# A change to a kernel

A Trainium2 kernel in Tile for eight cores. Each change is traced through the code before it is run; then its result is given, and at the end why.

## The inputs

From the reference program:

~~~python
D_MODEL = 1024
BATCH = 1
SEQ = 1024
DEPTH = 1
HEAD_DIM = 64
DILATIONS = (1, 4, 16)
KEYS_PER_QUERY = 128
WINDOWS = tuple(KEYS_PER_QUERY * d for d in DILATIONS)
N_GROUPS = len(DILATIONS)
HEADS_PER_GROUP = 4
ATT_HEADS = N_GROUPS * HEADS_PER_GROUP
ATT_WIDTH = ATT_HEADS * HEAD_DIM
ATT_OUT_WIDTH = HEADS_PER_GROUP * HEAD_DIM
QUERY_BLOCK = 64
N_BUCKETS = 32
MAX_DISTANCE = WINDOWS[-1]
RWKV_HEADS = D_MODEL // HEAD_DIM
RWKV_WIDTH = RWKV_HEADS * HEAD_DIM
DECAY_LORA = 64
ICLR_LORA = 64
GATE_LORA = 128
RWKV_COLS = 3 * RWKV_WIDTH + DECAY_LORA + ICLR_LORA + GATE_LORA
N_BRANCHES = 2
IN_COLS = 3 * ATT_WIDTH + RWKV_COLS + N_BRANCHES * D_MODEL
D_FF = 4 * D_MODEL
NORM_EPS = 1e-6
LN_X_EPS = 64e-5
L2_EPS = 1e-12
kernel_name = "hybrid_dilated_attn_rwkv7_gated_block"
_drawn_inputs = setup_float32
def setup_float32(seed: int = 0) -> dict:
    key = jax.random.key(0)
    ks = jax.random.split(key, 32)
    L = DEPTH
    nrm = lambda k, shape, scale: jax.random.normal(k, shape, jnp.float32) * scale
    gain = lambda k, shape: 1.0 + 0.05 * jax.random.normal(k, shape, jnp.float32)
    return {
        "x": nrm(ks[0], (BATCH, SEQ, D_MODEL), 1.0),
        "rel_bias": nrm(ks[1], (N_BUCKETS, ATT_HEADS), 0.2),
        "norm_mix_pre": gain(ks[2], (L, D_MODEL)),
        "norm_mix_post": gain(ks[3], (L, D_MODEL)),
        "norm_ffn_pre": gain(ks[4], (L, D_MODEL)),
        "norm_ffn_post": gain(ks[5], (L, D_MODEL)),
        "w_in": nrm(ks[6], (L, D_MODEL, IN_COLS), D_MODEL ** -0.5),
        "b_gate": nrm(ks[7], (L, N_BRANCHES * D_MODEL), 0.02),
        "shift_mu": jax.random.uniform(ks[8], (L, RWKV_COLS), jnp.float32),
        "w0": jax.random.uniform(ks[9], (L, RWKV_WIDTH), jnp.float32, -6.0, 1.0),
        "w_w2": nrm(ks[10], (L, DECAY_LORA, RWKV_WIDTH), 0.1 * DECAY_LORA ** -0.5),
        "a0": nrm(ks[11], (L, RWKV_WIDTH), 0.1),
        "w_a2": nrm(ks[12], (L, ICLR_LORA, RWKV_WIDTH), 0.5 * ICLR_LORA ** -0.5),
        "w_g2": nrm(ks[13], (L, GATE_LORA, RWKV_WIDTH), GATE_LORA ** -0.5),
        "k_k": 0.85 + 0.05 * jax.random.normal(ks[14], (L, RWKV_WIDTH), jnp.float32),
        "k_a": gain(ks[15], (L, RWKV_WIDTH)),
        "r_k": nrm(ks[16], (L, RWKV_HEADS, HEAD_DIM), 0.1),
        "ln_x_w": gain(ks[17], (L, RWKV_WIDTH)),
        "ln_x_b": nrm(ks[18], (L, RWKV_WIDTH), 0.02),
        "w_att_branch": nrm(ks[19], (L, ATT_OUT_WIDTH, D_MODEL), ATT_OUT_WIDTH ** -0.5),
        "w_rwkv_branch": nrm(ks[20], (L, RWKV_WIDTH, D_MODEL), RWKV_WIDTH ** -0.5),
        "w_out": nrm(ks[21], (L, D_MODEL, D_MODEL), D_MODEL ** -0.5),
        "w_ffn1": nrm(ks[22], (L, D_MODEL, D_FF), D_MODEL ** -0.5),
        "w_ffn2": nrm(ks[23], (L, D_FF, D_MODEL), D_FF ** -0.5),
    }
def setup_float32(seed=0):
    import zlib
    import numpy as np
    out = dict(_drawn_inputs(seed))
    spreads = {}
    factors = {'b_gate': 8.0, 'w_w2': 8.0, 'ln_x_b': 4.038}
    for name, (base, spread) in spreads.items():
        noise = np.random.default_rng([zlib.crc32(name.encode()), seed]).standard_normal(out[name].shape)
        drawn = base * np.exp(spread * noise) if base else spread * noise
        out[name] = __import__('jax').numpy.asarray(drawn.astype(out[name].dtype))
    for name, factor in factors.items():
        out[name] = (out[name] * factor).astype(out[name].dtype)
    return out
def setup_inputs():
    return {k: jnp.asarray(v).astype(jnp.bfloat16) for k, v in setup_float32(0).items()}
~~~

## The kernel

This version passes the check below. Parts that the changes do not touch are left out, as marked.

~~~python
import math
import ml_dtypes
import numpy as np
import concourse.bass as bass
from concourse import mybir
BF = mybir.dt.bfloat16
F32 = mybir.dt.float32
ACTF = mybir.ActivationFunctionType
ALU = mybir.AluOpType
AX = mybir.AxisListType
GROUPS = [list(range(8))]
C8 = ("core_a", "core_b", "hbm")
NEG = -1.0e30
DILS = (1, 4, 16)
STARTS = [0, 1, 2, 3, 4, 5, 6, 7, 8, 9, 10, 11, 12, 13, 14, 15, 16, 22, 30, 40, 54, 73, 99,
          134, 182, 246, 332, 450, 609, 825, 1117, 1513]
LVEC = (1280, 384, 384)
def input_shard_spec():
    return {
        "w0": (None, C8),
        "a0": (None, C8),
        "w_w2": (None, None, C8),
# ... lines 23 to 35 left out
    def lvl(b):
        return (((r // (2 * b)) == (c // (2 * b))) & ((r // b) % 2 == 0) & ((c // b) % 2 == 1)).astype(np.float32)
    def lvl_t(b):
        return (((r // (2 * b)) == (c // (2 * b))) & ((r // b) % 2 == 1) & ((c // b) % 2 == 0)).astype(np.float32)
    same = (i[:, None] // 64) == (i[None, :] // 64)
# ... lines 41 to 74 left out
def kernel(tc, ins, outs):
    nc = tc.nc
    pe, act, dve, pool, sp = nc.tensor, nc.scalar, nc.vector, nc.gpsimd, nc.sync
    PS = bass.MemoryType.PSUM
# ... lines 79 to 83 left out
    bias_dram = nc.dram_tensor("bias_vecs", [1, sum(LVEC)], BF)
    from contextlib import ExitStack
    with ExitStack() as ctx:
        cp = ctx.enter_context(tc.tile_pool(name="const", bufs=1))
        wp = ctx.enter_context(tc.tile_pool(name="wbig", bufs=4, side="right"))
        psa = ctx.enter_context(tc.tile_pool(name="psa", bufs=2, space=PS))
        psb = ctx.enter_context(tc.tile_pool(name="psb", bufs=3, space=PS))
        psc = ctx.enter_context(tc.tile_pool(name="psc", bufs=1, space=PS))
        def A():
            return psa.tile([128, 1024], F32, name="pa", tag="pa")
        def B(dt=F32):
            return psb.tile([128, 512] if dt is F32 else [128, 1024], dt, name="pb", tag="pb")
        p2 = ctx.enter_context(ExitStack())
        pp = p2.enter_context(tc.tile_pool(name="rw", bufs=1))
        p1 = ctx.enter_context(ExitStack())
        rp = p1.enter_context(tc.tile_pool(name="prep", bufs=1, side="right"))
        xp = p2.enter_context(tc.tile_pool(name="proj", bufs=1))
        p0 = ExitStack()
        x0 = p0.enter_context(tc.tile_pool(name="xload", bufs=1))
        def coll(*pairs):
            outs_ = [p[0] for p in pairs]
            with tc.collective(replica_groups=GROUPS, shared_outs=outs_, sems=1) as cc:
                (rsem,) = cc.sems
                inc = 0
                for o, i, kw in pairs:
                    inc += cc.remote_dma_broadcast_einops(o, i, remote_sem=rsem, **kw)
                cc.wait_inc(rsem, inc, acquire=outs_)
        warm = cp.tile([128, 128], BF, name="warm")
        pool.memset(warm[:], 0.0)
        mhalf = cp.tile([128, 16], F32, name="mhalf")
        pool.memset(mhalf[:], -0.5)
        pw = cp.tile([128, 1], F32, name="pw")
        pool.memset(pw[:], 1.0)
        pool.tensor_tensor(pw[:], pw[:], mhalf[:, 0:1], ALU.pow)
        wps = psb.tile([128, 512], F32, name="pb", tag="pb")
        for _ in range(40):
            pe.matmul(wps[:, 0:128], warm[:], warm[:], start=True, stop=True)
        lnb10 = cp.tile([128, 1], F32, name="lnb10")
        pool.memset(lnb10[:], 10.0 * math.log(2.0))
        rstm = rp.tile([128, 512], BF, name="rstm")
        pool.memset(rstm[:], 1.0)
        pool.memset(rstm[:].rearrange("p (c t) -> p c t", t=64)[:, :, 0:1], 0.0)
        EL = rp.tile([128, 16, 66], BF, name="EL")
        pool.memset(EL[:, :, 0:1], 1.0)
        NCC = 4 * 128 + 11 * 64 + 8
        cst = cp.tile([128, NCC], BF, name="cst")
        sp.dma_start(out=cst[:, 0:128], in_=c_const[:, 0:128])
        prow1 = cp.tile([8, 128], BF, name="prow1")
        pool.dma_start(out=prow1[:], in_=ins["norm_mix_pre"][0, :].rearrange("(a b) -> a b", a=8))
        xt = [x0.tile([128, 1024], BF, name=f"x{n}") for n in range(8)]
# ... lines 134 to 137 left out
        GC = R0 + 3328
        prow = cp.tile([28, 128], BF, name="prow")
# ... lines 140 to 150 left out
        wl = xp.tile([128, 8, 256], BF, name="wl")
        sp.dma_start(out=wl[:], in_=w_in[0, :, R0 + 3072:R0 + 3328].rearrange("(k p) c -> p k c", p=128))
        sp.dma_start(out=cst[:, 128:], in_=c_const[:, 128:])
        wr = xp.tile([128, 3, 8, 128], BF, name="wr")
        for j in (1, 0, 2):
            sp.dma_start(out=wr[:, j], in_=w_in[0, :, bass.ds(pid * 128 + R0 + j * 1024, 128)].rearrange("(k p) c -> p k c", p=128))
        relb = cp.tile([33, 3], BF, name="relb")
# ... lines 158 to 160 left out
        oh = [x0.tile([33, 1024], BF, name="oh0", tag="oh", bufs=1), x0.tile([33, 1024], BF, name="oh1", tag="oh1", bufs=1)]
# ... lines 162 to 165 left out
        def K(i):
            return cst[:, 512 + i * 64:512 + (i + 1) * 64]
# ... lines 168 to 172 left out
        wlo2 = cp.tile([128, 128], BF, name="wlo2")
        sp.dma_start(out=wlo2[0:64, :], in_=ins["w_w2"][0, :, :])
        sp.dma_start(out=wlo2[64:128, :], in_=ins["w_a2"][0, :, :])
        wg2 = cp.tile([128, 128], BF, name="wg2")
        sp.dma_start(out=wg2[:], in_=ins["w_g2"][0, :, :])
        wg = xp.tile([128, 8, 256], BF, name="wg")
        sp.dma_start(out=wg[:], in_=w_in[0, :, bass.ds(pid * 256 + GC, 256)].rearrange("(k p) c -> p k c", p=128))
        AORD = [(0, 0), (0, 1), (0, 2), (1, 1), (1, 2), (1, 0), (2, 1), (2, 2), (2, 0)]
        wa = xp.tile([128, 8, 576], BF, name="wa")
# ... lines 182 to 184 left out
        lnwb = cp.tile([128, 2, 128], BF, name="lnwb")
# ... lines 186 to 188 left out
        def wtile(pl, src, kk):
            t = pl.tile([128, kk, 4096 // kk], BF, name="wb", tag="wb")
            sp.dma_start(out=t[:], in_=src.rearrange("(k p) c -> p k c", p=128))
            return t
# ... lines 193 to 197 left out
        def wload(pl, n):
            for _ in range(n):
                wts.append(wtile(pl, *wsrc[len(wts)]))
        ssq = cp.tile([128, 9], F32, name="ssq")
        rst = cp.tile([128, 9], F32, name="rst")
        def rsq(dst, src, n, eps):
            pool.tensor_scalar(dst, src, 1.0 / 1024, eps, ALU.mult, ALU.add)
            pool.tensor_tensor(dst, dst, mhalf[:, 0:n], ALU.pow)
        hT = xp.tile([128, 8, 1024], BF, name="hT")
        diag = x0.tile([128, 8, 128], BF, name="diag")
        lnw_ = cp.tile([128, 1], F32, name="lnwarm")
# ... lines 209 to 211 left out
        gmix = cp.tile([128, 8], F32, name="gmix")
        dve.tensor_copy(gmix[:], pt1[:, 0:8])
        for _ in range(44):
# ... lines 215 to 225 left out
        def evac_scaled(i, out, in_, scale_ap):
            if i % 2 == 0:
                act.activation(out, in_, ACTF.Copy, scale=scale_ap)
            else:
                dve.tensor_scalar(out, in_, scale_ap, None, ALU.mult)
# ... lines 231 to 240 left out
        par_t = cp.tile([128, 28], F32, name="par_t")
        dve.tensor_copy(par_t[:], pt[:, 0:28])
        omu = cp.tile([128, 5], F32, name="omu")
        dve.tensor_scalar(omu[:], par_t[:, 0:5], -1.0, 1.0, ALU.mult, ALU.add)
        hb = cp.tile([128, 2], F32, name="hb")
        dve.tensor_scalar(hb[:], par_t[:, 5:7], 0.5, None, ALU.mult)
        hbg = cp.tile([128, 2], F32, name="hbg")
        dve.tensor_scalar(hbg[:], par_t[:, 26:28], 0.5, None, ALU.mult)
        kac = cp.tile([128, 2], F32, name="kac")
# ... lines 250 to 252 left out
        hrk = cp.tile([128, 2], BF, name="hrk")
        dve.tensor_scalar(hrk[:], hind, par_t[:, 9:10], None, ALU.mult)
        HT = [slice(0, 512), slice(512, 1024)]
        def shift(src, mi, out, hf):
            o = out if out.shape[1] == 512 else out[:, HT[hf]]
            f1 = rp.tile([128, 512], BF, name="f1", tag="f1", bufs=3)
            act.activation(f1[:], src[hf], ACTF.Copy, scale=omu[:, mi:mi + 1])
            dve.scalar_tensor_tensor(o[:, 1:512], src[hf][:, 0:511], par_t[:, mi:mi + 1], f1[:, 1:512], ALU.mult, ALU.add)
            if hf == 0:
                pool.tensor_copy(o[:, 0:1], f1[:, 0:1])
            else:
                dve.scalar_tensor_tensor(o[:, 0:1], src[0][:, 511:512], par_t[:, mi:mi + 1], f1[:, 0:1], ALU.mult, ALU.add)
        def proj(w):
            ts = [A()[:, 0:512], B()[:]]
            for nf in range(2):
                for k in range(8):
                    pe.matmul(ts[nf], w[:, k], hT[:, k, HT[nf]], start=(k == 0), stop=(k == 7))
            return ts
        def T2(name):
            return rp.tile([128, 1024], BF, name=name)
        def tmp(name, dt=BF):
            return rp.tile([128, 512] if dt is BF else [128, 1024], dt, name=name, tag="tmp" if dt is BF else "tmpf", bufs=11 if dt is BF else 3)
        kx, vx = T2("kx"), T2("vx")
        hs = range(2)
        AR = pp.tile([128, 8, 2, 128], BF, name="AR")
        EmL, ta, btl, ktl, rk, sg = T2("EmL"), T2("ta"), T2("btl"), T2("ktl"), T2("rk"), T2("sg")
        eLC = pp.tile([128, 16], F32, name="eLC")
# ... lines 280 to 290 left out
        for hf in hs:
            ss = psc.tile([128, 512], F32, name="pc", tag="pc")
# ... lines 293 to 301 left out
        for i, parts in enumerate((((0, 0, 512), (0, 512, 512)), ((0, 0, 256), (1, 256, 256), (1, 512, 128), (2, 640, 384)))):
            bvec = x0.tile([1, 1024], BF, name="bvec", tag="bvec", bufs=2)
            for nf in range(2):
                ps = psc.tile([128, 512], F32, name="pc", tag="pc")
# ... lines 306 to 328 left out
        for hf in hs:
# ... lines 330 to 339 left out
            def ar(i):
                return AR[:, bs, i, :].rearrange("p b (c t) -> p b c t", t=64)
            def b3(ap):
                return ap.rearrange("p (b c t) -> p b c t", c=2, t=64)
            def el(off):
                return EL[:].rearrange("p (b c) t -> p b c t", c=2)[:, bs, :, off:off + 64]
# ... lines 346 to 354 left out
        v1 = rp.tile([128, 1024], BF, name="v1")
# ... lines 356 to 358 left out
        lsend = rp.tile([128, 128], BF, name="lsend")
        p0.close()
        p3 = p2.enter_context(tc.tile_pool(name="units", bufs=1))
        bt12 = {}
        def bt0_load(r, a):
            t = pp.tile([128, 640], BF, name="bt0", tag="bt0", bufs=4)
            n0 = 512 + 128 * a
            sp.dma_start(out=t[:, 0:n0], in_=bass.AP(bias_dram, 131 - 128 * a - 2 * r, [[4, 128], [1, n0]]))
            return t
        for a in range(2):
            n1 = 128 + 128 * a
            t = pp.tile([128, 2, n1], BF, name=f"bt12_{a}")
# ... lines 371 to 375 left out
        def hown(k):
            return hT[:, k, :].rearrange("p (i r q) -> p r i q", r=2, q=2)[:, :, :, bass.ds(par, 1)]
        def attn_proj(c0, m, scale, name):
            ps = A()
            for k in range(8):
                pe.matmul(ps[0:m, 0:512].rearrange("p (r i) -> p r i", r=2), wa[:, k, c0:c0 + m], hown(k)[:, :, :, 0], start=(k == 0), stop=(k == 7))
            ts = []
            for i, sc in enumerate(scale):
                t = pp.tile([64, 512], BF, name=f"{name}{i}")
                act.activation(t[:], ps[64 * i:64 * i + 64, 0:512], ACTF.Copy, scale=sc)
                ts.append(t)
            return ts
        q0, q1 = attn_proj(0, 128, (0.125, 0.125), "t1")
        q2, k1 = attn_proj(128, 128, (0.125, 1.0), "t2")
        def U(name):
            return p3.tile([128, 16, 64], BF, name=name, tag="u", bufs=14)
        def K4(name, shape, dt=BF):
            return p3.tile(shape, dt, name=name, tag="k4", bufs=4)
        H = [slice(0, 64), slice(64, 128)]
        def m2(mask2, n):
            return mask2.rearrange("p (a c) -> p a c", a=1).broadcast_to([128, n, mask2.shape[1]])
        def uv(t, h):
            return t[:].rearrange("p (b h) c -> p b h c", h=2)[:, :, h, :]
        def v3(ap, n):
            return ap.rearrange("p (b c) -> p b c", b=n)
        btl_b = lambda b: btl[:, b * 128:(b + 1) * 128]
        ktl_b = lambda b: ktl[:, b * 128:(b + 1) * 128]
        QB = [range(0, 4), range(4, 8)]
        QS = [slice(0, 4), slice(4, 8)]
        QU = [slice(0, 8), slice(8, 16)]
        Nm, T_, TT_, RB = U("Nm"), U("T_"), U("TT_"), U("RB")
        Bt = K4("Bt", [128, 16, 128])
        KR = K4("KR", [128, 16, 2, 64])
        vt, be, ke = U("vt"), U("be"), U("ke")
        flq = lambda tl, q: tl[:, QU[q], :].rearrange("p b c -> p (b c)")
        for q in range(2):
# ... lines 412 to 418 left out
            psn = [B(), psc.tile([128, 512], F32, name="pc", tag="pc")]
# ... lines 420 to 430 left out
        def premask(lv):
            t = U("NL")
            for q in range(2):
                (dve if lv == 2 else pool).tensor_tensor(t[:, QU[q]], Nm[:, QU[q]], m2(m_lvl[lv], 8), ALU.mult)
            return t
        NLn = premask(2)
        ps = B()
# ... lines 438 to 440 left out
        lrec = rp.tile([128, 8, 128], BF, name="lrec")
        AG = dict(repeat="R p f -> S p R f")
        coll((lrec[:], lsend[:], AG))
        lr1 = [lrec[:, 0:4].rearrange("p r f -> p (r f)"), lrec[:, 4:8].rearrange("p r f -> p (r f)")]
        v12 = pp.tile([128, 4, 128], BF, name="v12")
        v0 = pp.tile([128, 8, 64], BF, name="v0")
        k0 = pp.tile([64, 1024], BF, name="k0")
        k2_ = pp.tile([64, 512], BF, name="k2_")
        def vproj():
            ps = A()
            for nf in range(2):
                for k in range(8):
                    pe.matmul(ps[:, HT[nf]], wa[:, k, 256:384], hT[:, k, HT[nf]], start=(k == 0), stop=(k == 7))
            act.activation(k0[:], ps[64:128, :], ACTF.Copy)
            act.activation(k2_[:].rearrange("p (r i) -> p r i", r=2), ps[0:64, :].rearrange("p (i r q) -> p r i q", r=2, q=2)[:, :, :, bass.ds(par, 1)][:, :, :, 0], ACTF.Copy)
            yield
            ps = A()
            for r in range(2):
                for a in range(2):
                    for k in range(8):
                        j = r * 2 + a
                        pe.matmul(ps[:, j * 128:(j + 1) * 128], hown(k)[:, r, a * 128:(a + 1) * 128, 0], wa[:, k, 384:512], start=(k == 0), stop=(k == 7))
            act.activation(v12[:].rearrange("p a b -> p (a b)"), ps[:, 0:512], ACTF.Copy)
            yield
            for n in range(8):
                for k in range(8):
                    pe.matmul(ps[:, 512 + n * 64:512 + (n + 1) * 64], hT[:, k, n * 128:(n + 1) * 128], wa[:, k, 512:576], start=(k == 0), stop=(k == 7))
            act.activation(v0[:].rearrange("p a b -> p (a b)"), ps[:, 512:1024], ACTF.Copy)
            yield
        oT = pp.tile([64, 8, 2, 32], BF, name="oT")
        def att_tile(r, a):
# ... lines 472 to 493 left out
            mx = pp.tile([128, 4], F32, name="mx", tag="mx", bufs=2)
            P = pp.tile([128, 1152], BF, name="P", tag="P", bufs=1)
            sm = pp.tile([128, 4], F32, name="sm", tag="sm", bufs=2)
# ... lines 497 to 511 left out
            PT = pp.tile([128, 9, 128], BF, name="PT", tag="PT", bufs=1)
            pt_ = psa.tile([128, 2048], BF, name="pt", tag="pa")
# ... lines 514 to 532 left out
        gsend = pp.tile([128, 8, 2, 128], BF, name="gsend")
        def gate(j):
            ps = A()
            for nf in range(2):
                for k in range(8):
                    pe.matmul(ps[:, HT[nf]], wg[:, k, j * 128:(j + 1) * 128], hT[:, k, HT[nf]], start=(k == 0), stop=(k == 7))
                    if k == 7:
                        act.activation(gsend[:, nf * 4:nf * 4 + 4, j, :], ps[:, HT[nf]].rearrange("p (s f) -> p s f", s=4), ACTF.Tanh, scale=0.5, bias=hbg[:, j:j + 1])
                    yield
        for hf in hs:
            lo = 1 - hf
            pool.tensor_tensor(v1[:, hf * 512 + lo:hf * 512 + 512], v1[:, hf * 512 + lo:hf * 512 + 512], vraw[:, hf * 512 + lo - 1:hf * 512 + 511], ALU.add)
        def side_work(q):
            psn = [B(), B()]
            for b in QB[q]:
                for h in range(2):
                    for c in range(2):
                        pe.matmul(psn[h][H[c], (b % 4) * 128:(b % 4 + 1) * 128], ktl_b(b)[H[h], H[c]], AR[H[h], b, :, H[c]], start=True, stop=True, skip_group_check=True)
            for h in range(2):
                act.activation(KR[:].rearrange("p (b h) a c -> p b h (a c)", h=2)[:, QS[q], h, :], v3(psn[h][:], 4), ACTF.Copy)
            pool.tensor_tensor(KR[:, QU[q], 0, :], KR[:, QU[q], 0, :], m2(m_upneg, 8), ALU.mult)
            pool.tensor_tensor(KR[:, QU[q], 1, :], KR[:, QU[q], 1, :], m2(m_upinc, 8), ALU.mult)
            pool.tensor_tensor(RB[:, QU[q]], RB[:, QU[q]], m2(m_upinc, 8), ALU.mult)
            yield
            for src, dst in ((lambda b: vx[:, b * 128:(b + 1) * 128], vt), (lambda b: AR[:, b, 0, :], None), (btl_b, be), (ktl_b, ke)):
                ps = B(BF)
                for j, b in enumerate(QB[q]):
                    pe.transpose(ps[:, j * 128:(j + 1) * 128], src(b), ident)
                if dst is None:
                    act.activation(Bt[:, QU[q], 0:64], ps[:, 0:512].rearrange("p (u i) -> p u i", i=64), ACTF.Copy, scale=-1.0)
                else:
                    act.activation(flq(dst, q), ps[:, 0:512], ACTF.Copy)
                yield
            ps = B()
            for j in range(8):
                u = q * 8 + j
                for c in range(2):
                    pe.matmul(ps[H[c], j * 64:(j + 1) * 64], KR[H[c], u, 0, :], vt[H[c], u, :], start=True, stop=True, skip_group_check=True)
            act.activation(Bt[:, QU[q], 64:128], v3(ps[:], 8), ACTF.Copy)
            yield
        def both(*gens):
            gens = list(gens)
            while gens:
                for g in list(gens):
                    try:
                        next(g)
                        yield
                    except StopIteration:
                        gens.remove(g)
        def serial(*gens):
            for g in gens:
                yield from g
        def fill(g, n=1):
            for _ in range(n):
                next(g, None)
        back = both(serial(side_work(0), side_work(1)), serial(vproj(), att_tile(0, 0), att_tile(1, 0), att_tile(0, 1)))
        last = att_tile(1, 1)
        gates = serial(gate(0), gate(1))
        for lv in (2, 4, 8, 16, 32):
            NL = NLn
            NLn = premask(2 * lv) if lv < 32 else None
            G = U("G")
            Tn = U("Tn") if lv < 32 else None
            TTn = U("TTn")
            for q in range(2):
                ps = B()
                for j in range(8):
                    u = q * 8 + j
                    for c in range(2):
                        pe.matmul(ps[H[c], j * 64:(j + 1) * 64], NL[H[c], u, :], TT_[H[c], u, :], start=True, stop=True, skip_group_check=True)
                act.activation(flq(G, q), ps[:], ACTF.Copy)
            fill(back, 2)
            for q in range(2):
                ps = B()
                for j in range(8):
                    u = q * 8 + j
                    for c in range(2):
                        pe.matmul(ps[H[c], j * 64:(j + 1) * 64], T_[H[c], u, :], G[H[c], u, :], start=True, stop=True, skip_group_check=True)
                dve.tensor_tensor(flq(TTn, q), ps[:], flq(TT_, q), ALU.add)
                if Tn is not None:
# ... lines 613 to 624 left out
            T_, TT_ = Tn, TTn
            if lv == 16:
# ... lines 627 to 633 left out
                bon = p3.tile([128, 16], F32, name="bon")
# ... lines 635 to 639 left out
                for hf in range(2):
                    gps = B()
                    for j in range(4):
                        b = hf * 4 + j
                        pe.matmul(gps[:, j * 128:(j + 1) * 128], sg[:, b * 128:(b + 1) * 128], wg2[:], start=True, stop=True)
                    act.activation(r8(gt)[:, QS[hf], :], v3(gps[:], 4), ACTF.Copy)
                pool.tensor_tensor(pre[:], pre[:], gt[:], ALU.mult)
                pool.tensor_tensor(r8(lg), r8(gt), m2(lnw, 8), ALU.mult)
        p1.close()
        wpb = ctx.enter_context(tc.tile_pool(name="wbigb", bufs=5, side="right"))
        watt = wpb.tile([64, 4, 1024], BF, name="watt", tag="wb")
        sp.dma_start(out=watt[:], in_=ins["w_att_branch"][0, :, :].rearrange("(h p) c -> p h c", p=64))
        wload(wpb, 4)
        x_own = wpb.tile([128, 1024], BF, name="x_own", bufs=1)
        act.dma_start(out=x_own[:], in_=ins["x"][0, bass.ds(pid * 128, 128), :])
        gpost = wpb.tile([128, 2, 1024], BF, name="gpost", bufs=1)
        act.dma_start(out=gpost[:, 0], in_=ins["norm_mix_post"][0:1, :].broadcast_to([128, 1024]))
        act.dma_start(out=gpost[:, 1], in_=ins["norm_ffn_post"][0:1, :].broadcast_to([128, 1024]))
        fill(back, 99)
        PQ = K4("PQ", [128, 16, 128])
        Ms = U("Ms")
        De = K4("De", [128, 16, 64], F32)
        S = U("S")
        pool.memset(S[:, 0, :], 0.0)
        Rp = p3.tile([128, 8, 128], BF, name="Rp", tag="u", bufs=14)
        yi = K4("yi", [128, 8, 2, 64], F32)
        for q in range(2):
            for r in range(2):
                ps = B()
                for j in range(4):
                    u = q * 8 + r * 4 + j
                    for c in range(2):
                        pe.matmul(ps[H[c], j * 128:(j + 1) * 128], TT_[H[c], u, :], Bt[H[c], u, :], start=True, stop=True, skip_group_check=True)
                o = PQ[:, q * 8 + r * 4:q * 8 + r * 4 + 4, :].rearrange("p b c -> p (b c)")
                if r == 0:
                    act.activation(o, ps[:], ACTF.Copy)
                else:
                    dve.tensor_copy(o, ps[:])
            psm = [B(), B()]
            for b in QB[q]:
                col = slice((b % 4) * 64, (b % 4) * 64 + 64)
                for h in range(2):
                    for c in range(2):
                        pe.matmul(psm[c][H[h], col], PQ[H[c], 2 * b + h, 0:64], be[H[c], 2 * b + h, :], start=True, stop=True, skip_group_check=True)
            for c in range(2):
                act.activation(Ms[:].rearrange("p (b c) j -> p b c j", c=2)[:, QS[q], c, :], v3(psm[c][:, 0:256], 4), ACTF.Copy)
            psd = [B(), B()]
            for b in QB[q]:
                col = slice((b % 4) * 64, (b % 4) * 64 + 64)
                for h in range(2):
                    for c in range(2):
                        pe.matmul(psd[c][H[h], col], be[H[c], 2 * b + h, :], PQ[H[c], 2 * b + h, 64:128], start=True, stop=False, skip_group_check=True)
                    for c in range(2):
                        pe.matmul(psd[c][H[h], col], ke[H[c], 2 * b + h, :], vt[H[c], 2 * b + h, :], start=False, stop=True, skip_group_check=True)
            for c in range(2):
                e = eLC[:].rearrange("p (b c) -> p b c", c=2)[:, QS[q], c:c + 1].broadcast_to([128, 4, 64])
                dve.tensor_tensor(De[:].rearrange("p (b c) i -> p b c i", c=2)[:, QS[q], c, :], v3(psd[c][:, 0:256], 4), e, ALU.mult)
        def ry(q):
            psr = [B(), B()]
            for b in QB[q]:
                col = slice((b % 4) * 64, (b % 4) * 64 + 64)
                for h in range(2):
                    for c in range(2):
                        pe.matmul(psr[c][H[h], col], PQ[H[c], 2 * b + h, 0:64], RB[H[c], 2 * b + h, :], start=True, stop=True, skip_group_check=True)
            for c in range(2):
                dve.tensor_tensor(Rp[:, QS[q], H[c]], v3(psr[c][:, 0:256], 4), AR[:, QS[q], 1, H[c]], ALU.add)
            psy = [B(), B()]
            for b in QB[q]:
                col = slice((b % 4) * 64, (b % 4) * 64 + 64)
                for h in range(2):
                    u = 2 * b + h
                    for c in range(2):
                        pe.matmul(psy[h][H[c], col], RB[H[c], u, :], PQ[H[c], u, 64:128], start=True, stop=False, skip_group_check=True)
                    for c in range(2):
                        pe.matmul(psy[h][H[c], col], KR[H[c], u, 1, :], vt[H[c], u, :], start=False, stop=True, skip_group_check=True)
            for h in range(2):
                act.activation(yi[:, QS[q], h, :], v3(psy[h][:, 0:256], 4), ACTF.Copy)
        st = p3.tile([128, 16, 6], F32, name="st")
        mv = p3.tile([128, 16, 2], F32, name="mv")
        rr = p3.tile([128, 16], F32, name="rr")
        yn, orw = U("yn"), U("orw")
        nmr = p3.tile([128, 16], F32, name="nmr")
        def post_a(b0, b1):
            us = slice(2 * b0, 2 * b1)
            nb_ = b1 - b0
            psy = [B(), B()]
            for b in range(b0, b1):
                for h in range(2):
                    for c in range(2):
                        pe.matmul(psy[h][H[c], (b - b0) * 64:(b - b0 + 1) * 64], Rp[H[h], b, H[c]], S[H[h], 2 * b + c, :], start=True, stop=True, skip_group_check=True)
            for h in range(2):
                dve.tensor_tensor(yi[:, b0:b1, h, :], yi[:, b0:b1, h, :], v3(psy[h][:, 0:nb_ * 64], nb_), ALU.add)
            for b in range(b0, b1):
                for h in range(2):
                    u = b * 2 + h
                    dve.bn_stats(st[:, u, :], yi[:, b, h, :])
                    dve.bn_aggr(mv[:, u, :], st[:, u, :])
            pool.tensor_scalar(rr[:, us], mv[:, us, 1], 1.0, 64e-5, ALU.mult, ALU.add)
            pool.tensor_tensor(rr[:, us], rr[:, us], mhalf[:, 0:2 * nb_], ALU.pow)
        def post_b(b0, b1):
            us = slice(2 * b0, 2 * b1)
            dve.scalar_tensor_tensor(nmr[:, us], mv[:, us, 0], -1.0, rr[:, us], ALU.mult, ALU.mult)
            for b in range(b0, b1):
                for h in range(2):
                    u = b * 2 + h
                    if h == 0:
                        dve.tensor_scalar(yn[:, u, :], yi[:, b, h, :], mv[:, u, 0:1], rr[:, u:u + 1], ALU.subtract, ALU.mult)
                    else:
                        act.activation(yn[:, u, :], yi[:, b, h, :], ACTF.Identity, scale=rr[:, u:u + 1], bias=nmr[:, u:u + 1])
            dve.tensor_tensor(yn[:, us, :], yn[:, us, :], lg[:, us, :], ALU.mult)
            dve.tensor_tensor(orw[:, us, :], yn[:, us, :], pre[:, us, :], ALU.add)
        cps = psc.tile([128, 8, 64], F32, name="pc", tag="pc")
        dve.tensor_copy(S[:, 1, :], De[:, 0, :])
        for c in range(1, 15):
            ps = cps[:, c % 8, :]
            for h in range(2):
                pe.matmul(ps[H[h]], Ms[H[h], c, :], S[H[h], c, :], start=True, stop=True, skip_group_check=True)
            dve.scalar_tensor_tensor(De[:, c, :], S[:, c, :], eLC[:, c:c + 1], De[:, c, :], ALU.mult, ALU.add)
            if c % 2 == 0:
                fill(last)
            else:
                fill(gates)
            dve.scalar_tensor_tensor(S[:, c + 1, :], ps, eLC[:, c:c + 1], De[:, c, :], ALU.mult, ALU.add)
            if c in (2, 4):
                ry(c // 2 - 1)
            for f, at, b0, b1 in ((post_a, 7, 0, 4), (post_b, 10, 0, 4), (post_a, 10, 4, 6), (post_b, 13, 4, 6), (post_a, 12, 6, 7),
                                  (post_b, 14, 6, 7), (post_a, 14, 7, 8), (post_b, 14, 7, 8)):
                if at == c:
                    f(b0, b1)
        fill(last, 9)
        oall = cp.tile([64, 8, 64], BF, name="oall")
        A2A = dict(rearrange="R p S f -> S p R f")
        coll((oall[:], oT[:].rearrange("p s r i -> p s (r i)"), A2A))
        rall = cp.tile([128, 8, 128], BF, name="rall")
        coll((rall[:], orw[:].rearrange("p (b h) i -> p b (h i)", h=2), A2A))
        fill(gates, 99)
        thg = cp.tile([128, 16, 128], BF, name="thg")
        coll((thg[:].rearrange("p (r j) f -> p r (j f)", j=2), gsend[:].rearrange("p s j f -> p s (j f)"), A2A))
        att_n = cp.tile([64, 4, 128], BF, name="att_n")
        for h in range(4):
            act.activation(att_n[:, h, :].rearrange("k (i r p) -> k p r i", r=2, p=2),
                             oall[:, 2 * h:2 * h + 2, :].rearrange("k p (r i) -> k p r i", r=2), ACTF.Copy)
        m0 = thg[:, 0:8]
        pa = A()
        for m in range(8):
            for h in range(4):
                pe.matmul(pa[:, m * 128:(m + 1) * 128], watt[:, h, m * 128:(m + 1) * 128], att_n[:, h, :], start=(h == 0), stop=(h == 3))
        fl2 = lambda ap: ap.rearrange("p a b -> p (a b)")
        dve.scalar_tensor_tensor(fl2(m0), fl2(thg[:, 0:8]), 1.0, pa[:], ALU.add, ALU.mult)
        p2.close()
        wp2 = ctx.enter_context(tc.tile_pool(name="wbig2", bufs=11, side="right"))
# ... lines 791 to 793 left out
        tp = ctx.enter_context(tc.tile_pool(name="tail", bufs=1))
        rT = tp.tile([128, 8, 128], BF, name="rT")
# ... lines 796 to 803 left out
        mT = tp.tile([128, 8, 128], BF, name="mT")
        for m4 in range(4):
# ... lines 806 to 811 left out
            m1 = tp.tile([128, 256], BF, name="m1", tag="m1", bufs=2)
# ... lines 813 to 818 left out
        tst = tp.tile([128, 16], F32, name="tst")
        jk = fl2(rT[:])
        def col(i):
            return tst[:, i:i + 1]
        pog = tp.tile([128, 1024], BF, name="pog")
        def sq_and_gain(ps, g, out, i):
            for nf in range(2):
                act.activation(jk[:, HT[nf]], ps[:, HT[nf]], ACTF.Square, accum_out=col(i + nf))
                dve.tensor_tensor(out[:, HT[1 - nf]], ps[:, HT[1 - nf]], gpost[:, g, HT[1 - nf]], ALU.mult)
            dve.tensor_tensor(col(i), col(i), col(i + 1), ALU.add)
# ... lines 829 to 831 left out
        dg2 = tp.tile([128, 128], BF, name="dg2")
        dve.tensor_scalar(dg2[:], ident, col(2), 0.5, ALU.mult, ALU.mult)
        h2T = tp.tile([128, 8, 128], BF, name="h2T")
        for k4 in range(2):
# ... lines 836 to 846 left out
        x1 = tp.tile([128, 1024], F32, name="x1")
# ... lines 848 to 854 left out
        hff = tp.tile([128, 32, 128], BF, name="hff")
        for j in range(8):
# ... lines 857 to 860 left out
            rl = tp.tile([128, 512], BF, name="rl", tag="rl", bufs=2)
# ... lines 862 to 867 left out
        pfg = tp.tile([128, 1024], F32, name="pfg")
# ... lines 869 to 873 left out
        for nf in range(2):
            dve.scalar_tensor_tensor(res[:, nf], pfg[:, HT[nf]], col(11), x1[:, HT[nf]], ALU.mult, ALU.add)
            every = wp.tile([128, 8, 512], BF, name="every", tag="wb")
# ... lines 877 to 880 left out
~~~

## The check

Each version is built for the chip and then run in the instruction-level simulator with its race detector on. The run must end, and the outputs must be finite and agree with the reference within bounds. A version can fail by a data race, a semaphore race, a deadlock, NaN or inf, wrong values, a read of memory that it has not written, or a refusal by the build. The simulator fills memory that was never written with NaN and refuses most reads of bytes that still belong to an earlier tile. Tile gives a tile its slot at its first write; tiles of one tag take their slots in the order in which the code first writes them, while other ready work may be reordered; a deadlock over slots is found when the kernel is built.

## Change 1, to the kernel above

~~~diff
--- before.py
+++ after.py
@@ -585,8 +585,7 @@
         def fill(g, n=1):
             for _ in range(n):
                 next(g, None)
-        back = both(serial(side_work(0), side_work(1)), serial(vproj(), att_tile(0, 0), att_tile(1, 0), att_tile(0, 1)))
-        last = att_tile(1, 1)
+        back = both(serial(side_work(0), side_work(1)), serial(vproj(), att_tile(0, 0), att_tile(1, 0), att_tile(0, 1), att_tile(1, 1)))
         gates = serial(gate(0), gate(1))
         for lv in (2, 4, 8, 16, 32):
             NL = NLn
@@ -662,111 +661,146 @@
         S = U("S")
         pool.memset(S[:, 0, :], 0.0)
         Rp = p3.tile([128, 8, 128], BF, name="Rp", tag="u", bufs=14)
-        yi = K4("yi", [128, 8, 2, 64], F32)
-        for q in range(2):
-            for r in range(2):
-                ps = B()
-                for j in range(4):
-                    u = q * 8 + r * 4 + j
-                    for c in range(2):
-                        pe.matmul(ps[H[c], j * 128:(j + 1) * 128], TT_[H[c], u, :], Bt[H[c], u, :], start=True, stop=True, skip_group_check=True)
-                o = PQ[:, q * 8 + r * 4:q * 8 + r * 4 + 4, :].rearrange("p b c -> p (b c)")
-                if r == 0:
-                    act.activation(o, ps[:], ACTF.Copy)
-                else:
-                    dve.tensor_copy(o, ps[:])
-            psm = [B(), B()]
-            for b in QB[q]:
-                col = slice((b % 4) * 64, (b % 4) * 64 + 64)
-                for h in range(2):
-                    for c in range(2):
-                        pe.matmul(psm[c][H[h], col], PQ[H[c], 2 * b + h, 0:64], be[H[c], 2 * b + h, :], start=True, stop=True, skip_group_check=True)
-            for c in range(2):
-                act.activation(Ms[:].rearrange("p (b c) j -> p b c j", c=2)[:, QS[q], c, :], v3(psm[c][:, 0:256], 4), ACTF.Copy)
-            psd = [B(), B()]
-            for b in QB[q]:
-                col = slice((b % 4) * 64, (b % 4) * 64 + 64)
-                for h in range(2):
-                    for c in range(2):
-                        pe.matmul(psd[c][H[h], col], be[H[c], 2 * b + h, :], PQ[H[c], 2 * b + h, 64:128], start=True, stop=False, skip_group_check=True)
-                    for c in range(2):
-                        pe.matmul(psd[c][H[h], col], ke[H[c], 2 * b + h, :], vt[H[c], 2 * b + h, :], start=False, stop=True, skip_group_check=True)
-            for c in range(2):
-                e = eLC[:].rearrange("p (b c) -> p b c", c=2)[:, QS[q], c:c + 1].broadcast_to([128, 4, 64])
-                dve.tensor_tensor(De[:].rearrange("p (b c) i -> p b c i", c=2)[:, QS[q], c, :], v3(psd[c][:, 0:256], 4), e, ALU.mult)
-        def ry(q):
-            psr = [B(), B()]
-            for b in QB[q]:
-                col = slice((b % 4) * 64, (b % 4) * 64 + 64)
-                for h in range(2):
-                    for c in range(2):
-                        pe.matmul(psr[c][H[h], col], PQ[H[c], 2 * b + h, 0:64], RB[H[c], 2 * b + h, :], start=True, stop=True, skip_group_check=True)
-            for c in range(2):
-                dve.tensor_tensor(Rp[:, QS[q], H[c]], v3(psr[c][:, 0:256], 4), AR[:, QS[q], 1, H[c]], ALU.add)
-            psy = [B(), B()]
-            for b in QB[q]:
-                col = slice((b % 4) * 64, (b % 4) * 64 + 64)
+        orw, yn = U("orw"), U("yn")
+        st = p3.tile([128, 16, 6], F32, name="st")
+        mv = p3.tile([128, 16, 2], F32, name="mv")
+        rr = p3.tile([128, 16], F32, name="rr")
+        nmr = p3.tile([128, 16], F32, name="nmr")
+        ysb = {}
+        quad = {}
+        def cb(ap):
+            return ap.rearrange("p (b c) j -> p c b j", c=2)
+        def pq_mm(i):
+            quad[i] = B()
+            for j in range(4):
+                u = i * 4 + j
+                for c in range(2):
+                    pe.matmul(quad[i][H[c], j * 128:(j + 1) * 128], TT_[H[c], u, :], Bt[H[c], u, :], start=True, stop=True, skip_group_check=True)
+        def pq_evac(i):
+            o = PQ[:, i * 4:i * 4 + 4, :].rearrange("p b c -> p (b c)")
+            if i == 0:
+                act.activation(o[:, 0:256], quad[i][:, 0:256], ACTF.Copy)
+                dve.tensor_copy(o[:, 256:512], quad[i][:, 256:512])
+            else:
+                act.activation(o, quad[i][:], ACTF.Copy)
+        def qv(i, k):
+            return quad[i][:].rearrange("p (c k b j) -> p k c b j", c=2, k=4, b=2)[:, k]
+        def qs(i, k, c, b):
+            o = c * 512 + k * 128 + (b % 2) * 64
+            return quad[i][:, o:o + 64]
+        def md_mm(i):
+            quad[i] = A()
+            for b in (2 * i, 2 * i + 1):
                 for h in range(2):
                     u = 2 * b + h
                     for c in range(2):
-                        pe.matmul(psy[h][H[c], col], RB[H[c], u, :], PQ[H[c], u, 64:128], start=True, stop=False, skip_group_check=True)
+                        pe.matmul(qs(i, 0, c, b)[H[h]], PQ[H[c], u, 0:64], be[H[c], u, :], start=True, stop=True, skip_group_check=True)
+            for b in (2 * i, 2 * i + 1):
+                for h in range(2):
+                    u = 2 * b + h
                     for c in range(2):
-                        pe.matmul(psy[h][H[c], col], KR[H[c], u, 1, :], vt[H[c], u, :], start=False, stop=True, skip_group_check=True)
+                        pe.matmul(qs(i, 1, c, b)[H[h]], be[H[c], u, :], PQ[H[c], u, 64:128], start=True, stop=False, skip_group_check=True)
+                    for c in range(2):
+                        pe.matmul(qs(i, 1, c, b)[H[h]], ke[H[c], u, :], vt[H[c], u, :], start=False, stop=True, skip_group_check=True)
+        def md_evac(i):
+            cs = slice(4 * i, 4 * i + 4)
+            act.activation(cb(Ms[:, cs]), qv(i, 0), ACTF.Copy)
+            dve.tensor_tensor(cb(De[:, cs]), qv(i, 1), cb(eLC[:, cs].rearrange("p (c o) -> p c o", o=1)).broadcast_to([128, 2, 2, 64]), ALU.mult)
+        def r_mm(i):
+            for b in (2 * i, 2 * i + 1):
+                for h in range(2):
+                    u = 2 * b + h
+                    for c in range(2):
+                        pe.matmul(qs(i, 2, c, b)[H[h]], PQ[H[c], u, 0:64], RB[H[c], u, :], start=True, stop=True, skip_group_check=True)
+        def r_evac(i):
+            bs = slice(2 * i, 2 * i + 2)
+            v = lambda ap: ap.rearrange("p b (c t) -> p c b t", c=2)
+            dve.tensor_tensor(v(Rp[:, bs, :]), qv(i, 2), v(AR[:, bs, 1, :]), ALU.add)
+        yi = K4("yi", [128, 8, 2, 64], F32)
+        def y_mm(b):
+            if b == 0:
+                ysb[0], ysb[1] = B(), B()
+            col = slice(b * 64, b * 64 + 64)
             for h in range(2):
-                act.activation(yi[:, QS[q], h, :], v3(psy[h][:, 0:256], 4), ACTF.Copy)
-        st = p3.tile([128, 16, 6], F32, name="st")
-        mv = p3.tile([128, 16, 2], F32, name="mv")
-        rr = p3.tile([128, 16], F32, name="rr")
-        yn, orw = U("yn"), U("orw")
-        nmr = p3.tile([128, 16], F32, name="nmr")
-        def post_a(b0, b1):
-            us = slice(2 * b0, 2 * b1)
-            nb_ = b1 - b0
-            psy = [B(), B()]
-            for b in range(b0, b1):
+                u = 2 * b + h
+                for c in range(2):
+                    pe.matmul(ysb[h][H[c], col], RB[H[c], u, :], PQ[H[c], u, 64:128], start=True, stop=False, skip_group_check=True)
+                for c in range(2):
+                    pe.matmul(ysb[h][H[c], col], KR[H[c], u, 1, :], vt[H[c], u, :], start=False, stop=True, skip_group_check=True)
+        def y_evac(i):
+            for h in range(2):
+                act.activation(yi[:, 2 * i:2 * i + 2, h, :], v3(ysb[h][:, i * 128:i * 128 + 128], 2), ACTF.Copy)
+        def yv(u):
+            return yi[:, u // 2, u % 2, :]
+        def post_mm(b):
+            if b == 0:
+                ysb[2] = A()
+            for h in range(2):
+                for c in range(2):
+                    o = h * 512 + b * 64
+                    pe.matmul(ysb[2][H[c], o:o + 64], Rp[H[h], b, H[c]], S[H[h], 2 * b + c, :], start=True, stop=True, skip_group_check=True)
+        def y_add(b0, b1):
+            v = yi[:, b0:b1].rearrange("p b h i -> p h b i")
+            dve.tensor_tensor(v, v, ysb[2][:].rearrange("p (h b i) -> p h b i", h=2, i=64)[:, :, b0:b1], ALU.add)
+        micro = []
+        def pop(n):
+            for _ in range(min(n, len(micro))):
+                micro.pop(0)()
+        def post(b0, b1, late):
+            u0, u1 = 2 * b0, 2 * b1
+            us = slice(u0, u1)
+            micro.append(lambda: y_add(b0, b1))
+            for u in range(u0, u1):
+                micro.append(lambda u=u: dve.bn_stats(st[:, u, :], yv(u)))
+                micro.append(lambda u=u: dve.bn_aggr(mv[:, u, :], st[:, u, :]))
+            def scale():
+                pool.tensor_scalar(rr[:, us], mv[:, us, 1], 1.0, 64e-5, ALU.mult, ALU.add)
+                pool.tensor_tensor(rr[:, us], rr[:, us], mhalf[:, 0:u1 - u0], ALU.pow)
+                if not late:
+                    pool.tensor_scalar(nmr[:, us], mv[:, us, 0], -1.0, None, ALU.mult)
+                    pool.tensor_tensor(nmr[:, us], nmr[:, us], rr[:, us], ALU.mult)
+                    for u in range(u0, u1):
+                        act.activation(yn[:, u, :], yv(u), ACTF.Identity, scale=rr[:, u:u + 1], bias=nmr[:, u:u + 1])
+                    pool.tensor_tensor(yn[:, us, :], yn[:, us, :], lg[:, us, :], ALU.mult)
+                    pool.tensor_tensor(orw[:, us, :], yn[:, us, :], pre[:, us, :], ALU.add)
+            micro.append(scale)
+            if late:
+                for u in range(u0, u1):
+                    micro.append(lambda u=u: dve.scalar_tensor_tensor(yn[:, u, :], yv(u), mv[:, u, 0:1], lg[:, u, :], ALU.subtract, ALU.mult))
+                for u in range(u0, u1):
+                    micro.append(lambda u=u: dve.scalar_tensor_tensor(orw[:, u, :], yn[:, u, :], rr[:, u:u + 1], pre[:, u, :], ALU.mult, ALU.add))
+        EN = mybir.EngineType
+        with tc.manual_schedule(engines={EN.PE, EN.DVE, EN.Activation}):
+            pq_mm(0)
+            pq_evac(0)
+            md_mm(0)
+            md_evac(0)
+            cps = psc.tile([128, 8, 64], F32, name="pc", tag="pc")
+            dve.tensor_copy(S[:, 1, :], De[:, 0, :])
+            pe_work = {1: (lambda: r_mm(0), lambda: pq_mm(1)), 2: (lambda: md_mm(1),), 3: (lambda: r_mm(1), lambda: y_mm(0)),
+                       4: (lambda: y_mm(1), lambda: pq_mm(2)), 5: (lambda: post_mm(0), lambda: post_mm(1)),
+                       6: (lambda: md_mm(2),), 7: (lambda: r_mm(2), lambda: y_mm(2)), 8: (lambda: y_mm(3), lambda: pq_mm(3)),
+                       9: (lambda: post_mm(2), lambda: post_mm(3)), 10: (lambda: md_mm(3),),
+                       11: (lambda: r_mm(3), lambda: y_mm(4)), 12: (lambda: y_mm(5), lambda: post_mm(4), lambda: post_mm(5)),
+                       13: (lambda: y_mm(6), lambda: y_mm(7)), 14: (lambda: post_mm(6),)}
+            evac = {1: (lambda: r_evac(0), lambda: pq_evac(1)), 2: (lambda: md_evac(1),), 3: (lambda: r_evac(1),),
+                    4: (lambda: pq_evac(2),), 5: (lambda: y_evac(0), lambda: post(0, 2, False)), 6: (lambda: md_evac(2),), 7: (lambda: r_evac(2),),
+                    8: (lambda: pq_evac(3),), 9: (lambda: y_evac(1), lambda: post(2, 4, False)), 10: (lambda: md_evac(3),), 11: (lambda: r_evac(3),),
+                    12: (lambda: y_evac(2), lambda: post(4, 6, True)), 13: (lambda: y_evac(3),), 14: (lambda: post(6, 7, True),)}
+            for c in range(1, 15):
+                ps = cps[:, c % 8, :]
                 for h in range(2):
-                    for c in range(2):
-                        pe.matmul(psy[h][H[c], (b - b0) * 64:(b - b0 + 1) * 64], Rp[H[h], b, H[c]], S[H[h], 2 * b + c, :], start=True, stop=True, skip_group_check=True)
-            for h in range(2):
-                dve.tensor_tensor(yi[:, b0:b1, h, :], yi[:, b0:b1, h, :], v3(psy[h][:, 0:nb_ * 64], nb_), ALU.add)
-            for b in range(b0, b1):
-                for h in range(2):
-                    u = b * 2 + h
-                    dve.bn_stats(st[:, u, :], yi[:, b, h, :])
-                    dve.bn_aggr(mv[:, u, :], st[:, u, :])
-            pool.tensor_scalar(rr[:, us], mv[:, us, 1], 1.0, 64e-5, ALU.mult, ALU.add)
-            pool.tensor_tensor(rr[:, us], rr[:, us], mhalf[:, 0:2 * nb_], ALU.pow)
-        def post_b(b0, b1):
-            us = slice(2 * b0, 2 * b1)
-            dve.scalar_tensor_tensor(nmr[:, us], mv[:, us, 0], -1.0, rr[:, us], ALU.mult, ALU.mult)
-            for b in range(b0, b1):
-                for h in range(2):
-                    u = b * 2 + h
-                    if h == 0:
-                        dve.tensor_scalar(yn[:, u, :], yi[:, b, h, :], mv[:, u, 0:1], rr[:, u:u + 1], ALU.subtract, ALU.mult)
-                    else:
-                        act.activation(yn[:, u, :], yi[:, b, h, :], ACTF.Identity, scale=rr[:, u:u + 1], bias=nmr[:, u:u + 1])
-            dve.tensor_tensor(yn[:, us, :], yn[:, us, :], lg[:, us, :], ALU.mult)
-            dve.tensor_tensor(orw[:, us, :], yn[:, us, :], pre[:, us, :], ALU.add)
-        cps = psc.tile([128, 8, 64], F32, name="pc", tag="pc")
-        dve.tensor_copy(S[:, 1, :], De[:, 0, :])
-        for c in range(1, 15):
-            ps = cps[:, c % 8, :]
-            for h in range(2):
-                pe.matmul(ps[H[h]], Ms[H[h], c, :], S[H[h], c, :], start=True, stop=True, skip_group_check=True)
-            dve.scalar_tensor_tensor(De[:, c, :], S[:, c, :], eLC[:, c:c + 1], De[:, c, :], ALU.mult, ALU.add)
-            if c % 2 == 0:
-                fill(last)
-            else:
-                fill(gates)
-            dve.scalar_tensor_tensor(S[:, c + 1, :], ps, eLC[:, c:c + 1], De[:, c, :], ALU.mult, ALU.add)
-            if c in (2, 4):
-                ry(c // 2 - 1)
-            for f, at, b0, b1 in ((post_a, 7, 0, 4), (post_b, 10, 0, 4), (post_a, 10, 4, 6), (post_b, 13, 4, 6), (post_a, 12, 6, 7),
-                                  (post_b, 14, 6, 7), (post_a, 14, 7, 8), (post_b, 14, 7, 8)):
-                if at == c:
-                    f(b0, b1)
-        fill(last, 9)
+                    pe.matmul(ps[H[h]], Ms[H[h], c, :], S[H[h], c, :], start=True, stop=True, skip_group_check=True)
+                dve.scalar_tensor_tensor(De[:, c, :], S[:, c, :], eLC[:, c:c + 1], De[:, c, :], ALU.mult, ALU.add)
+                for f in pe_work[c]:
+                    f()
+                dve.scalar_tensor_tensor(S[:, c + 1, :], ps, eLC[:, c:c + 1], De[:, c, :], ALU.mult, ALU.add)
+                for f in evac.get(c, ()):
+                    f()
+                pop(3 if c < 14 else 0)
+            post_mm(7)
+            post(7, 8, True)
+            pop(99)
         oall = cp.tile([64, 8, 64], BF, name="oall")
         A2A = dict(rearrange="R p S f -> S p R f")
         coll((oall[:], oT[:].rearrange("p s r i -> p s (r i)"), A2A))
~~~

### Trace

1. The diff, hunk by hunk.
 - Hunk 1: `att_tile(1, 1)` moves from `last` into the end of `back`; `last` disappears. It touches tag "pa" and the attention tiles.
 - Hunk 2, head: `yi` moves below `md_evac`; `orw`, `yn`, `st`, `mv`, `rr`, `nmr` move up. Tags "u" (14 slots) and "k4" (4 slots).
 - Hunk 2, helpers: the two-pass `for q in range(2)` block, `ry`, `post_a` and `post_b` go. In their place are `pq_mm/pq_evac` (tag "pb"), `md_mm/md_evac` and `r_mm/r_evac` (tag "pa", two banks), `y_mm/y_evac` (two "pb" tiles), `post_mm/y_add` (one "pa" tile) and the list `micro`.
 - Hunk 2, loop: everything is placed under `tc.manual_schedule(engines={EN.PE, EN.DVE, EN.Activation})`, with `pe_work` and `evac` giving the trip for each piece. `fill(last)` and `fill(gates)` leave the loop.

2. Hunk 1. Is any use of `last` left? `fill(last)` and `fill(last, 9)` are both removed. The tile is now drained by `fill(back, 99)`, before the loop, and `oT` is still sent after it. The body of `att_tile` is partly left out, so its yield count cannot be formed here; a serial chain of a few generators is far from 99 steps on the printed parts. `gates` is drained by the unchanged `fill(gates, 99)` before the collective that sends `gsend`, so that data is complete.

3. Indexing of the "pa" quad tiles. `qs` gives column `c*512 + k*128 + (b%2)*64`; `qv` splits 1024 as c=2, k=4, b=2, j=64, which is the same map. `cb(Ms[:, cs])` takes chunk index 2b+c to (c, b), as the old `"p (b c) j -> p b c j"` did. The eLC view becomes [128,2,2,1], broadcast to [128,2,2,64]. `r_evac` views `Rp[:, bs, :]` as c, b, t against `AR[:, bs, 1, :]`. Shapes agree, and k=3 is never read.

4. Do accumulation bits survive? In `md_mm`, for one (b, h), the start matmuls go to c=0 and c=1, which are columns 0.. and 512.., different banks, followed by the `start=False` matmuls on the same columns. No other start reaches that bank and those quadrants between the two. The Trainium skill (PSUM) says a `first_mm` clears bits, not data, over bank × quadrants, so finished columns keep their sums. In `y_mm`, bank follows h and quadrants follow c, and each pair closes before the next b. The groups are sound.

5. Tag "pb", 3 slots. pq0 is written first and released by `pq_evac(0)`; pq1 at c=1, released at c=1; `ysb[0]`, `ysb[1]` at c=3, held until `y_evac(3)` at c=13; pq2 at c=4 and pq3 at c=8 share the remaining slot in turn, since `pq_evac(2)` runs at c=4. At most three are live, with slots taken from the free pool.

6. Tag "pa", 2 slots. md0 lives until `r_evac(0)` (c=1), md1 from c=2 to `r_evac(1)` (c=3), `ysb[2]` from c=5 to the last `y_add`, md2 from c=6 to c=7, md3 from c=10 to c=11. At c=6 the live ones are `ysb[2]` and md2. Two slots suffice.

7. Tag "u". Still live at the loop are RB, vt, be, ke, the last TT_, and new Ms, S, Rp, yn, orw, plus those of `pre`, `lg` that the left-out lines may put there: at most 12 of 14. The set is the same as before, and nothing there is written ahead of a needed release.

8. Tag "k4": `p3.tile(shape, dt, name=name, tag="k4", bufs=4)`. The printed users are `Bt`, `KR`, `PQ`, `De`, `yi`, which is five tiles for four slots, each 4096 bytes per partition. The fifth to be written must reuse the slot of one that is fully read. Order of first writes: Bt and KR in `side_work`, PQ in `pq_evac(0)`, De in `md_evac(0)`, then yi in `y_evac(0)`. Which of the four is finished when yi is written?

9. Old code: PQ for all 16 units was formed in the `for q` block before the loop, so the last read of Bt (`Bt[H[c], u, :]`, u=15) preceded `ry(0)` at c=2, where yi was first written. Slot reuse was from Bt.

10. New code, last reads:
 - Bt: `pq_mm(i)` reads `Bt[H[c], u, :]` for u = 4i..4i+3. i=0 before the loop, i=1 at c=1, i=2 at c=4, and i=3 at c=8 (`8: (lambda: y_mm(3), lambda: pq_mm(3))`). Bt is done at c=8.
 - KR: `y_mm(7)` at c=13.
 - PQ: also `y_mm(7)` at c=13.
 - De: read through c=14.
 yi's first write is `5: (lambda: y_evac(0), ...)`, on ACT at c=5. No k4 slot is free before c=8.

11. Does moving the `K4("yi", ...)` call lower down help? No: a slot is given at first write, and that write is at c=5 whatever the place of the call.

12. Can PE reach `pq_mm(3)` while `y_evac(0)` waits? PE, DVE and ACT follow the coded order.
 - c=5: DVE writes `S[:, 6, :]`; ACT comes to `y_evac(0)` and needs a slot. `post(0, 2, False)` queues `y_add(0, 2)`, and `pop(3)` issues it on DVE, where it reads yi, so DVE waits for ACT.
 - c=6: PE has `S[:, 6]` and `Ms[:, 6]` (from `md_evac(1)`, c=2), so the two state matmuls and `md_mm(2)` can go. The DVE write of `S[:, 7, :]` sits behind `y_add`.
 - c=7: PE's first matmul reads `S[H[h], 7, :]`, which has not been written. PE stops, two trips before `pq_mm(3)` at c=8.
 So ACT waits for Bt's release, the release waits for PE at c=8, PE waits for `S[:, 7]` on DVE, and DVE waits for yi from ACT.

13. Could reordering break the ring? The three engines in it are the ones held to coded order. Even moving `y_add` back would leave `md_evac(2)`'s ACT half behind `y_evac(0)`, and trip 8 reads `Ms[:, 8]` from it, ahead of `pq_mm(3)`. The ring stays closed. An unseen line can add k4 users but cannot end Bt's use before c=8.

14. Remaining places. `micro` drains through `pop(99)`. `pool.tensor_scalar` and `pool.tensor_tensor` in `scale` take only SBUF operands (`rr`, `mv`, `mhalf`, `nmr`, `yn`, `lg`, `pre`, `orw`), as GpSimd requires. `y_add` has one PSUM input on DVE, and `r_evac` has one PSUM and one SBUF input. `yn` is written before it is read in both the late and early paths. No fault is seen there.

15. Weighing: values, banks, "pb", "pa" and "u" hold. The "k4" shortage occurs on every schedule that keeps the coded order, and comes before any output. The forecast is a deadlock over slots between `y_evac(0)` and `pq_mm(3)`, met when the kernel is built.

Verdict before the run: it deadlocks (chance of passing: 3 in 100).

### Result

The version deadlocked.

~~~text
concourse.bass_interp.DeadlockException: Deadlock detected!
Tile wb_2377 (needed by I-2378, InstDMACopy from kernel.py::191) is waiting for a slot of tag 'wb' (without tag= or offset=, a tile's tag is its name) of pool 'wbigb' (bufs=5); all of that tag's slots are held by watt_1730, wb_1732, wb_1734, wb_1736, wb_1738.
Tile yi_1824 (needed by I-1979, InstActivation from kernel.py::732) is waiting for a slot of tag 'k4' of pool 'units' (bufs=4); all of that tag's slots are held by Bt_701, De_1814, KR_702, PQ_1812.
If the tiles on a line above must be live at the same time, raise bufs= for their tag or give some of them another tag.
Core 0, ins I-1980, InstActivation from kernel.py::732 deadlocked waiting for instruction I-1979, InstActivation from kernel.py::732 to start in instruction I-1980
Core 0, ins I-1981, InstTensorTensor from kernel.py::744 deadlocked waiting for instruction I-1979, InstActivation from kernel.py::732 to complete in instruction I-1981
Core 0, ins I-1981, InstTensorTensor from kernel.py::744 deadlocked waiting for instruction I-1980, InstActivation from kernel.py::732 to complete in instruction I-1981
Core 0, ins I-1982, InstBNStats from kernel.py::754 deadlocked waiting for instruction I-1979, InstActivation from kernel.py::732 to complete in instruction I-1982
Core 0, ins I-1982, InstBNStats from kernel.py::754 deadlocked waiting for instruction I-1981, InstTensorTensor from kernel.py::744 to complete in instruction I-1982
Core 0, ins I-1983, InstBNStatsAggregate from kernel.py::755 deadlocked waiting for instruction I-1982, InstBNStats from kernel.py::754 to complete in instruction I-1983
Core 0, ins I-1986, InstTensorScalarPtr from kernel.py::794 deadlocked waiting for instruction I-1983, InstBNStatsAggregate from kernel.py::755 to start in instruction I-1986
Core 0, ins I-2012, InstTensorScalarPtr from kernel.py::797 deadlocked waiting for instruction I-1986, InstTensorScalarPtr from kernel.py::794 to complete in instruction I-2012
[cut]
~~~

## Trying a fix

Steps 8 to 12: yi_1824 waits for k4 (bufs=4), held by Bt_701, De_1814, KR_702, PQ_1812; the log is cut. yi needs storage outside k4; two 2048-byte halves fit tags "P" and "PT", free after `fill(back, 99)`, without growing SBUF.

~~~diff
--- before.py
+++ after.py
@@ -717,5 +717,7 @@
             v = lambda ap: ap.rearrange("p b (c t) -> p c b t", c=2)
             dve.tensor_tensor(v(Rp[:, bs, :]), qv(i, 2), v(AR[:, bs, 1, :]), ALU.add)
-        yi = K4("yi", [128, 8, 2, 64], F32)
+        yi = [pp.tile([128, 4, 2, 64], F32, name=f"yi{i}", tag=t, bufs=1) for i, t in enumerate(("P", "PT"))]
+        def yb(b0, b1):
+            return yi[b0 // 4][:, b0 % 4:b0 % 4 + b1 - b0]
         def y_mm(b):
             if b == 0:
@@ -730,7 +732,7 @@
         def y_evac(i):
             for h in range(2):
-                act.activation(yi[:, 2 * i:2 * i + 2, h, :], v3(ysb[h][:, i * 128:i * 128 + 128], 2), ACTF.Copy)
+                act.activation(yb(2 * i, 2 * i + 2)[:, :, h, :], v3(ysb[h][:, i * 128:i * 128 + 128], 2), ACTF.Copy)
         def yv(u):
-            return yi[:, u // 2, u % 2, :]
+            return yi[u // 8][:, (u // 2) % 4, u % 2, :]
         def post_mm(b):
             if b == 0:
@@ -741,5 +743,5 @@
                     pe.matmul(ysb[2][H[c], o:o + 64], Rp[H[h], b, H[c]], S[H[h], 2 * b + c, :], start=True, stop=True, skip_group_check=True)
         def y_add(b0, b1):
-            v = yi[:, b0:b1].rearrange("p b h i -> p h b i")
+            v = yb(b0, b1).rearrange("p b h i -> p h b i")
             dve.tensor_tensor(v, v, ysb[2][:].rearrange("p (h b i) -> p h b i", h=2, i=64)[:, :, b0:b1], ALU.add)
         micro = []
~~~

Each half takes 4*2*64*4 = 2048 bytes; P and PT slots hold 2304. All attention tiles are coded before the loop, so both slots are released without waiting for it. Block ranges never cross block 4, so the split indexing holds. The k4 tag keeps four users. The remaining risk is a left-out user of the u or pb tags, or a fault in later trips that the early stop hid; the printed counts make that modest. Chance of passing: 83 in 100.

The patched version passed the check.

The run confirms the cure: `yi` gets its storage and the ring is gone; the only added order is that its halves wait for the last uses of "P" and "PT" by attention tiles coded before the loop. The patched version was not run on a chip. That "P" and "PT" are "free after `fill(back, 99)`" rests partly on left-out lines of `att_tile`; the pass bears it out for the check. What it gives up is that attention work coded after the loop's first `y_evac` would have to wait for the slot of "P", and after `y_evac(2)` for that of "PT" too. No other place shows the slip.

## Why change 1 failed

The case is decided by Tile's rule, stated under the check, that a tile gets its slot at its first write: with four slots, the fifth tile of a tag can be written only once one of the four has had its last use. Before the change the two-pass `for q` block, coded ahead of the loop, held every read of `Bt`, so its slot was free when `ry(0)` first wrote `yi`. The `wb_2377` wait concerns a later weight load and is likely a consequence.

On a chip. The build stops while the instructions are being ordered, so no program exists and nothing reaches a chip.

The trace in hindsight. The forecast was right, by the true cause. Steps 8, 10 and 12 decided it.

Step 12 is false in "two trips before `pq_mm(3)` at c=8": PE stops at c=7, one trip before it. The ring is the same. Step 4's "columns 0.. and 512.." name the first columns of the two banks; the accumulated k=1 slices begin at columns 128 and 640, and its conclusion stands.

Step 7's "The set is the same as before" holds for the users of tag "u" but not for the tiles live at the loop: before the change the last reads of the final `TT_`, `be` and `ke` were coded ahead of the loop. Its "at most 12 of 14" rests on left-out lines, as does step 2's yield count. The result settles neither number directly. The patched version leaves the "u" users and the drains as they were and passes, so neither is at fault for the check.

To carry over. When a change interleaves producers and consumers that formerly ran in separate passes under a fixed engine order, recount each shared tag by trip: set each tile's first write against the last use of the tile whose slot it must inherit.
